# A change to a kernel

A Trainium2 kernel in Tile. Each change is traced through the code before it is run; then its result is given, and at the end why.

## The inputs

From the reference program:

~~~python
D_MODEL = 2048
BATCH = 1
SEQ = 256
DEPTH = 1
ATTN_HEADS = 16
ATTN_HEAD_DIM = D_MODEL // ATTN_HEADS
ATTN_WIDTH = ATTN_HEADS * ATTN_HEAD_DIM
DILATED_PATTERNS = ((128, 1), (512, 4), (2048, 16))
ATTN_BLOCK = 128
SSM_EXPAND = 2
SSM_INNER = SSM_EXPAND * D_MODEL
SSM_HEAD_DIM = 64
SSM_HEADS = SSM_INNER // SSM_HEAD_DIM
SSM_GROUPS = 8
SSM_STATE = 128
SSM_CONV = 4
SSM_CHUNK = 128
SSM_CONV_DIM = SSM_INNER + 2 * SSM_GROUPS * SSM_STATE
RMS_EPS = 1e-6
IN_SIZES = (ATTN_WIDTH, ATTN_WIDTH, ATTN_WIDTH, ATTN_WIDTH,
            SSM_INNER, SSM_CONV_DIM, SSM_HEADS, D_MODEL, D_MODEL)
N_IN = 4 * ATTN_WIDTH + SSM_INNER + SSM_CONV_DIM + SSM_HEADS + 2 * D_MODEL
kernel_name = 'hybrid_dilated_attn_ssd_block'
_drawn_inputs = setup_inputs
def setup_inputs(seed: int = 0) -> dict:
    key = jax.random.key(seed)
    ks = jax.random.split(key, 16)
    f32 = jnp.float32
    def dense(k, fan_in, fan_out):
        return jax.random.normal(k, (DEPTH, fan_in, fan_out), f32) * fan_in ** -0.5
    def gain(k, n):
        return 1.0 + 0.02 * jax.random.normal(k, (DEPTH, n), f32)
    x = jax.random.normal(ks[0], (BATCH, SEQ, D_MODEL), f32)
    norm_w = gain(ks[1], D_MODEL)
    w_in = dense(ks[2], D_MODEL, N_IN)
    conv_w = jax.random.normal(ks[3], (DEPTH, SSM_CONV, SSM_CONV_DIM), f32) * SSM_CONV ** -0.5
    conv_b = 0.01 * jax.random.normal(ks[4], (DEPTH, SSM_CONV_DIM), f32)
    u = jax.random.uniform(ks[5], (DEPTH, SSM_HEADS), f32)
    dt0 = jnp.exp(u * (math.log(0.1) - math.log(0.001)) + math.log(0.001))
    dt_bias = dt0 + jnp.log(-jnp.expm1(-dt0))
    a_log = jnp.log(jax.random.uniform(ks[6], (DEPTH, SSM_HEADS), f32, 1.0, 16.0))
    d_skip = gain(ks[7], SSM_HEADS)
    ssm_norm_w = gain(ks[8], SSM_INNER)
    w_attn_branch = dense(ks[9], ATTN_WIDTH, D_MODEL)
    w_ssm_branch = dense(ks[10], SSM_INNER, D_MODEL)
    w_out = dense(ks[11], D_MODEL, D_MODEL)
    final_norm_w = 1.0 + 0.02 * jax.random.normal(ks[12], (D_MODEL,), f32)
    return {'x': x, 'norm_w': norm_w, 'w_in': w_in, 'conv_w': conv_w, 'conv_b': conv_b,
            'dt_bias': dt_bias, 'a_log': a_log, 'd_skip': d_skip, 'ssm_norm_w': ssm_norm_w,
            'w_attn_branch': w_attn_branch, 'w_ssm_branch': w_ssm_branch, 'w_out': w_out,
            'final_norm_w': final_norm_w}
def setup_inputs(seed=0):
    import zlib
    import numpy as np
    out = dict(_drawn_inputs(seed))
    spreads = {}
    factors = {'norm_w': 3.446,
     'conv_b': 27.121,
     'd_skip': 64.0,
     'ssm_norm_w': 28.607,
     'final_norm_w': 8.424}
    for name, (base, spread) in spreads.items():
        noise = np.random.default_rng([zlib.crc32(name.encode()), seed]).standard_normal(out[name].shape)
        drawn = base * np.exp(spread * noise) if base else spread * noise
        out[name] = jnp.asarray(drawn.astype(out[name].dtype))
    for name, factor in factors.items():
        out[name] = (out[name] * factor).astype(out[name].dtype)
    return out
~~~

## The kernel

This version passes the check below. Parts that the changes do not touch are left out, as marked.

~~~python
from contextlib import ExitStack, nullcontext
import numpy as np
import concourse.bass as bass
import concourse.tile as tile
from concourse import mybir
from concourse._compat import with_exitstack
F32 = mybir.dt.float32
F32R = mybir.dt.float32r
AF = mybir.ActivationFunctionType
ALU = mybir.AluOpType
PSUM = bass.MemoryType.PSUM
P = 128
S = 256
D = 2048
NH = 16
INNER = 4096
GROUPS = 8
SH = 64
EPS = 1e-6
KT = D // P
UNIT = 1024
UK = 8
UB = 2
SCALE = float(P) ** -0.5
L_AHEAD = 120
M_AHEAD = 200
T_LAGS = 1, 1
W_BUFS, H_BUFS = 5, 4
N_WARM = 4
X_CUTS = ((0, 1), (1, 2), (2, 4), (4, 6), (6, 8), (8, 10))
N_FINE = 4
N_ACT_X = 1
DT_LAG, CB_LAG, TURN_LAG, GT_LAG, Y_LAG, S_LAG, M_LAG = 2, 5, 3, 2, 11, 2, 2
Y_AFTER = 0, 0
GS_BEFORE = {0: (0, 1), 4: (2,)}
A_ORDERS = {0: (0, 1, 2, 4, 3, 6, 5, 7), 2: (0, 2, 1, 4, 3, 6, 5, 7)}
V_ORDERS = {0: (0, 1, 2, 4, 3, 5, 6, 7), 2: (0, 2, 1, 4, 3, 5, 6, 7)}
G_ORDERS = {c: (0, 2, 1, 4, 3, 5, 6, 7) for c in (0, 2)}
O_LEFT = {0: {0: (0, 3), 4: (1, 5)}, 2: {}}
O_ORDERS = {0: (0, 1, 2, 4, 3, 6, 5, 7), 2: None}
RX_UNITS = {c: 16 + c for c in range(1, 8)}
NEG = -1.0e30
S_QUADS = {
    ("ssm", 0): (5, 7, 8, 10, 11, 13), ("ssm", 2): (3, 5, 7, 8, 10, 11, 13),
    ("v", 0): (2, 4, 5, 6), ("v", 2): (2, 4, 5, 6), ("ga", 0): (2, 4, 5, 6), ("ga", 2): (2, 4, 5, 6),
    ("attn", 0): (2, 4, 6), ("attn", 2): (2, 4, 6), ("out", 0): (3, 5), ("out", 2): (3, 5),
}
SX_Y = S_QUADS[("ssm", 2)]
Y_SPARE = {q: int(q in S_QUADS[("ssm", 0)] and q in S_QUADS[("ssm", 2)]) for q in SX_Y}
SX_X = (2, 4, 5, 6)
O_BEHIND = 7, 14, 15, 17
SUMS_ATT = [(t, q) for t in [(n, c) for n in ("ga", "attn", "out") for c in (0, 2)] for q in S_QUADS[t]]
ATT_QUADS = sorted({*S_QUADS[("attn", 0)], *S_QUADS[("attn", 2)]})
SUMS_SSM = [(t, q) for t in (("ssm", 0), ("ssm", 2), ("v", 0), ("v", 2)) for q in S_QUADS[t]]
SUM_UNITS = 2, 9, 16
LEFT_EVERY, ATT_EVERY = 11, 4
SUM_LAG = 3
OFF_Q, OFF_K, OFF_V, OFF_ZA = 0, D, 2 * D, 3 * D
OFF_ZS = 4 * D
OFF_X = OFF_ZS + INNER
OFF_B = OFF_X + INNER
OFF_C = OFF_B + GROUPS * P
OFF_DT = OFF_C + GROUPS * P
OFF_GA = OFF_DT + SH
OFF_GS = OFF_GA + D
def weight_plan():
    plan = []
    def cols(tag, src, off, n_kt):
        plan.append((tag, "a", src, off, n_kt, P))
    def rows(tag, src, off, n_kt):
        plan.append((tag, "b", src, off, n_kt, 512))
    def pair(tag, src, off, n_kt):
        plan.append((tag, "p", src, off, n_kt, 1024))
    plan.append((("first", 0), "m", "w_in", (OFF_B, OFF_C, OFF_X, OFF_ZS), KT, 512))
    plan.append((("dt", 0), "a", "w_in", OFF_DT, KT, SH))
    for g in range(GROUPS):
        for c in GS_BEFORE.get(g, ()):
            rows(("gs", c), "w_in", OFF_GS + c * 512, KT)
        if g > 0:
# ... lines 80 to 85 left out
    for c in (0, 2):
        pair(("ssm", c), "w_ssm_branch", c * 512, 2 * KT)
    for c in (0, 2):
        pair(("v", c), "w_in", OFF_V + c * 512, KT)
# ... lines 90 to 93 left out
    for c in (0, 2):
        pair(("ga", c), "w_in", OFF_GA + c * 512, KT)
    for c in (0, 2):
        pair(("attn", c), "w_attn_branch", c * 512, KT)
    for c in (0, 2):
        pair(("out", c), "w_out", c * 512, KT)
    return plan
PLAN = weight_plan()
FIRST = {}
N_UNITS = 0
# ... lines 104 to 106 left out
def lay_weights(mats):
    out = np.empty((N_UNITS, P, UNIT), np.float32)
    for tag, form, src, off, n_kt, w in PLAN:
        if form == "m":
            m = np.concatenate([mats[src][:, o : o + P] for o in off], axis=1)
        else:
            m = mats[src][:, off : off + w]
        uk = UNIT // w
        n = n_kt // uk
        if form == "p":
            m = m.reshape(n // 2, 2, P, 2, 512)
            for q in range(n // 2):
                f = FIRST[tag] + 2 * q
                if q in S_QUADS[tag]:
                    out[f] = np.concatenate([m[q, 0, :, 0], m[q, 1, :, 0]], axis=1)
                    out[f + 1] = np.concatenate([m[q, 0, :, 1], m[q, 1, :, 1]], axis=1)
                else:
                    out[f : f + 2] = m[q].reshape(2, P, UNIT)
            continue
        out[FIRST[tag] : FIRST[tag] + n] = m.reshape(n, uk, P, w).transpose(0, 2, 1, 3).reshape(n, P, UNIT)
    return out
N_PK = 16 + 4 * 48 + 48 + 32 + 32 + 2
def lay_params(norm_w, conv_w, conv_b, ssm_norm_w, d_skip, dt_bias, a_log):
    pk = np.zeros((P, N_PK), np.float32)
    pk[:, 0:16] = norm_w.reshape(16, P).T
    pk[:, 16:208] = conv_w.reshape(4, 48, P).transpose(2, 0, 1).reshape(P, 192)
    pk[:, 208:256] = conv_b.reshape(48, P).T
    pk[:, 256:288] = ssm_norm_w.reshape(32, P).T
    pk[:64, 288:320] = d_skip.reshape(32, 2)[:, 0][None, :]
    pk[64:, 288:320] = d_skip.reshape(32, 2)[:, 1][None, :]
    pk[:SH, 320] = dt_bias
    pk[:SH, 321] = a_log
    return pk
N_CST = 384 * 3 + 128 * 3
# ... lines 141 to 146 left out
    m2 = (dist >= 0) & (dist % 4 == 0)
# ... lines 148 to 160 left out
def hybrid_block(ctx: ExitStack, tc: tile.TileContext, wall, xt, x, pk_d, cst_d, fw_d, out):
# ... lines 162 to 164 left out
    lead = ctx.enter_context(tc.tile_pool(name="lead", bufs=1))
    big = ctx.enter_context(tc.tile_pool(name="big", bufs=1))
    stream = ctx.enter_context(tc.tile_pool(name="stream", bufs=4))
    cpool = ctx.enter_context(tc.tile_pool(name="const", bufs=1))
    dram = ctx.enter_context(tc.tile_pool(name="dram", bufs=1, space=bass.MemoryType.DRAM))
    ps = ctx.enter_context(tc.tile_pool(name="ps", bufs=1, space=PSUM))
    pk = lead.tile([P, N_PK], F32, name="pk", tag="pk")
    half = lead.tile([P, 2], F32, name="half", tag="half")
    a_neg = lead.tile([SH, 1], F32, name="a_neg", tag="a_neg")
    cw = lead.tile([P, 240], F32, name="cw", tag="cw")
    XT = big.tile([P, KT, 2 * S], F32R, name="XT", tag="xm")
    cst = cpool.tile([P, N_CST - 768], F32, name="cst", tag="cst")
# ... lines 177 to 182 left out
    def bank(tag, bufs, name):
        return ps.tile([P, 512], F32, name=name, tag=tag, bufs=bufs)
# ... lines 185 to 188 left out
    def behind_unit(n, f):
        on_unit.setdefault(n, []).append(f)
    def ring(name):
        return stream.tile([P, UNIT], F32, name=name, tag="w", bufs=W_BUFS)
    def spill(kept, key, name, src, shape):
        kept[key] = dram.tile([P, *shape], F32, name=name, tag=name)
        nc.sync.dma_start(kept[key], src)
    def sum_jobs(jobs, units, places):
        def get(tag, q, t, b11, behind):
            n = FIRST[tag] + 2 * q
            for dst, src in ((t, wall[n + 1]), (b11, wall[n, :, :512])):
                gp.tensor_copy(dst[:, 0:1], behind)
                nc.sync.dma_start(dst, src)
        def add(tag, q, t, b11, res, behind):
            gp.tensor_copy(res[:, 0:1], behind)
            ve.tensor_tensor(res[:, :512], t[:, :512], b11, ALU.subtract)
            ve.tensor_tensor(res[:, 512:], t[:, 512:], res[:, :512], ALU.subtract)
            spill(presum, (tag, q), f"t_{tag[0]}{tag[1]}_{q}", res, [UNIT])
# ... lines 207 to 210 left out
    def load(n, cuts=(0, UNIT)):
        if n not in loaded:
            loaded[n] = stream.tile([P, UNIT], F32, name=f"w{n}", tag="w", bufs=W_BUFS)
        for a, b in zip(cuts, cuts[1:]):
            nc.sync.dma_start(loaded[n][:, a:b], wall[n, :, a:b])
    def unit(n, shape):
# ... lines 217 to 219 left out
        h = stream.tile([P, UNIT], F32R, name=f"h{n}", tag="h", bufs=H_BUFS)
        l = stream.tile([P, UNIT], F32R, name=f"l{n}", tag="l", bufs=H_BUFS)
# ... lines 222 to 230 left out
    def split(src, hi, lo, scale=1.0):
        ac.activation(hi, src, AF.Copy, scale=scale)
        if isinstance(scale, float):
            ve.tensor_tensor(lo, src, hi.bitcast(F32), ALU.subtract)
        else:
            ve.scalar_tensor_tensor(lo, src, scale, hi.bitcast(F32), ALU.mult, ALU.subtract)
    def blocks(t, c):
        return [t[:, i, (c + j) * 512 : (c + j + 1) * 512] for i in range(2) for j in range(2)]
    def kt_of(t, kt):
        return t[kt // 8][:, kt % 8, :] if isinstance(t, list) else t[:, kt, :]
    def two_kts(t, q):
        t, q = (t[q // 4], q % 4) if isinstance(t, list) else (t, q)
        return t[:, 2 * q : 2 * q + 2, :]
    now = [0]
    due = []
    def after(ticks, f, inside=0):
        due.append((now[0] + ticks + inside / 2, f))
    def run_due(until):
        while True:
            ready = [d for d in due if d[0] <= until]
            if not ready:
                break
            d = min(ready, key=lambda e: e[0])
            due.remove(d)
            d[1]()
    def tick(final=False):
        now[0] += 1
        run_due(float("inf") if final else now[0])
    def gemm_a(tag, xs_of, acc=None):
        tick()
        name = f"{tag[0]}{tag[1]}"
# ... lines 262 to 272 left out
    def gemm_dt(src):
# ... lines 274 to 280 left out
        for u, tag in enumerate("hl"):
            hl = stream.tile([P, UNIT], F32R, name=f"{tag}{n}", tag=tag, bufs=H_BUFS)
# ... lines 283 to 293 left out
        return acc
    def project(tag, acc=None):
        return gemm_a(tag, lambda kt: XT[:, kt, :], acc)
    def gemm_first(tag, prepare, load_on):
        name = f"{tag[0]}{tag[1]}"
        accs = [bank("g", 4, f"ps_{name}_{j}") for j in range(4)]
        for u in range(KT // UB):
# ... lines 301 to 306 left out
            for kk in range(UB):
                kt = u * UB + kk
                m = kt_of(yT, kt)
                for j, acc in enumerate(accs):
                    js = slice(j * P, (j + 1) * P)
                    pe.matmul(acc, h[:, kk, js], m, start=(kt == 0), stop=False)
                    pe.matmul(acc[:, S:], l[:, kk, js], m[:, :S], start=False, stop=(kt == KT - 1))
        return accs
    def evac(acc, out_ap, name, scale=1.0):
        lo = ev.tile([P, S], F32, name=f"lo_{name}", tag="lo", bufs=2)
        ac.activation(lo, acc[:, S:], AF.Copy, scale=scale)
        if scale == 1.0:
            ve.tensor_tensor(out_ap, acc[:, :S], lo, ALU.add)
        else:
            ve.scalar_tensor_tensor(out_ap, acc[:, :S], scale, lo, ALU.mult, ALU.add)
    def th_tile(name):
        if ev is ssm_pool[0]:
            return ev.tile([P, S], F32, name=f"th_{name}", tag="th", bufs=2)
        return lead.tile([P, S], F32, name=f"th_{name}", tag="pk")
    def half_silu(h, out_ap, name):
        th = th_tile(name)
        ac.activation(th, h, AF.Tanh)
        ve.scalar_tensor_tensor(out_ap, th, 1.0, h, ALU.add, ALU.mult)
    def gemm_b(tag, x_of, acc="g"):
        name = f"{tag[0]}{tag[1]}"
        accs = [bank(acc, 4 if acc == "g" else 2, f"ps_{name}_{i}") for i in range(2)]
        for u in range(KT // UB):
            if u % 2 == 0:
                tick()
            h, l = unit(FIRST[tag] + u, (UB, 512))
            for kk in range(UB):
                kt = u * UB + kk
                x = x_of(kt)
                for i in range(2):
                    xh = x[:, i * P : (i + 1) * P]
                    xl = x[:, S + i * P : S + (i + 1) * P]
                    pe.matmul(accs[i], xh, h[:, kk], start=(kt == 0), stop=False)
                    pe.matmul(accs[i], xh, l[:, kk], start=False, stop=False)
                    pe.matmul(accs[i], xl, h[:, kk], start=False, stop=(kt == KT - 1))
        return accs
    def keep_left(key, x, spare, t):
        sx = t.bitcast(F32R).rearrange("p (e n s) -> p e n s", e=2, n=4)[:, :, spare:]
        turn_x(sx, t.rearrange("p (n m) -> p n m", n=2), x, spare)
        spill(lefts, key, f"sxd_{key[0]}{key[1]}", sx.bitcast(F32), [2, 4 - spare, P])
    def plain_unit(tag, q):
        return FIRST[tag] + 2 * max(n for n in range(q + 1) if n not in S_QUADS[tag])
    def new_sx(pool, bufs, spare, name):
        return pool.tile([P, 2, 4 - spare, P], F32R, name=f"sx_{name}", tag=f"sx{spare}", bufs=bufs)
    def fetch_left(kept, pool, bufs, key, x, spare, u):
        def get(behind):
            sx = new_sx(pool, bufs, spare, f"{key[0]}{key[1]}")
            gp.tensor_copy(sx[:, 0, 0, 0:1], behind)
            nc.sync.dma_start(sx.bitcast(F32), lefts[key])
            kept[key[1]] = left_parts(sx, x, spare)
        behind_unit(u, get)
    def left_parts(sx, x, spare):
        parts = [(sx[:, 0, n], sx[:, 1, n]) for n in range(4 - spare)]
        return [(x[:, 0, P:S], x[:, 0, S + P :])] + parts if spare else parts
    def turn_x(sx, temp, x, spare=0):
        a = temp[:, 0].rearrange("p (k i s) -> p k i s", k=2, i=2)
# ... lines 367 to 369 left out
        a11, a21, a12, a22 = a[:, 0, 0], a[:, 0, 1], a[:, 1, 0], a[:, 1, 1]
        ve.tensor_tensor(s[:, 0], a21, a22, ALU.add)
        ve.tensor_tensor(s[:, 1], a21, a11, ALU.subtract)
        ve.tensor_tensor(s[:, 2], s[:, 0], a11, ALU.subtract)
        ve.tensor_tensor(s[:, 3], a12, s[:, 2], ALU.subtract)
        if spare:
            split(s[:, 0], x[:, 0, P:S], x[:, 0, S + P :])
        split(s[:, spare:], sx[:, 0], sx[:, 1])
        return left_parts(sx, x, spare)
    def gemm_pair(tag, x_of, n_kt, sxs, swap, extra={}, close=1, order=None):
        name = f"{tag[0]}{tag[1]}"
        quads = S_QUADS[tag]
        n_q = n_kt // 2
        first = FIRST[tag]
        tags = ("g", "g", "g", "g"), ("m1", "m1", "m2", "m2")
        e_tags, p_tags = tags[::-1] if swap else tags
        def banks(ts, s):
            return [bank(t, 4 if t == "g" else 2, f"{s}_{name}_{n}") for n, t in enumerate(ts)]
        def triple(acc, xh, xl, h, l, start, stop):
            pe.matmul(acc, xh, h, start=start, stop=False)
            pe.matmul(acc, xh, l, start=False, stop=False)
            pe.matmul(acc, xl, h, start=False, stop=stop)
        es = banks(e_tags, "ps")
        prods = []
        order = order or range(n_q)
        seven = [q for q in order if q in quads]
        for at, q in enumerate(order):
            tick()
            for f in extra.get(q, ()):
                f()
            ks = [x_of(2 * q + k) for k in range(2)]
            a = [[(x[:, i * P : (i + 1) * P], x[:, S + i * P : S + (i + 1) * P]) for x in ks] for i in range(2)]
            n = first + 2 * q
            if q not in quads:
                ready = [] if at <= n_q - close else ready
                ready += [(a, k, *unit(n + k, (2, 512))) for k in range(2)]
                if n_q - close <= at < n_q - 1:
                    continue
                steps = [(e, i, c) for e in ready for i in range(2) for c in range(2)]
                if at == n_q - 1:
                    steps.sort(key=lambda s: s[1:])
                for e, i, c in steps:
                    ae, k, h, l = e
                    triple(
                        es[2 * i + c], *ae[i][k], h[:, c], l[:, c],
                        start=(at == 0 and k == 0), stop=(at == n_q - 1 and e is ready[-1]),
                    )
                continue
            if not prods:
                prods = banks(p_tags, "pp")
            made = (tag, q) in presum
            wa, wb = ring(f"wa{n}"), ring(f"wb{n}")
            nc.sync.dma_start(wa, wall[n])
            if made:
                wt = ring(f"wt{n}")
                nc.sync.dma_start(wt, presum[tag, q])
                nc.sync.dma_start(wb[:, 512:], wall[n + 1, :, 512:])
            else:
                wt = wb
                nc.sync.dma_start(wb, wall[n + 1])
            def hl(where, suffix, tags, bufs):
                return [
                    where.tile([P, UNIT], F32R, name=f"{t}{suffix}{n}", tag=t, bufs=bufs) for t in tags
                ]
            def part(src, h, l):
                ac.activation(h, src, AF.Copy)
                ve.tensor_tensor(l, src, h.bitcast(F32), ALU.subtract)
            two = lambda t: t.rearrange("p (k m) -> p k m", k=2)
            with tc.high_priority(L_AHEAD):
                if not made:
                    ve.tensor_tensor(wt[:, :512], wt[:, :512], wa[:, :512], ALU.subtract)
                ha, la = hl(stream, "a", "hl", H_BUFS)
                part(wa, ha, la)
                hc, lc = hl(stream, "c", "hl", H_BUFS)
                part(wb[:, 512:], hc[:, :512], lc[:, :512])
                if not made:
                    ve.tensor_tensor(wt[:, 512:], wt[:, 512:], wt[:, :512], ALU.subtract)
                t2 = wt[:, 512:].unsqueeze(1).to_broadcast([P, 2, 512])
                ve.tensor_tensor(two(wa), two(wa), t2, ALU.subtract)
                ht, lt = hl(mul, "t", ("ht", "lt"), 2)
                part(wt, ht, lt)
                hu, lu = hl(mul, "u", ("ht", "lt"), 2)
                part(wa, hu, lu)
            sx = sxs[q]
            lo, hi = slice(0, 512), slice(512, 1024)
            go, end = q == seven[0], q == seven[-1]
            for acc, x, h, l, cs, own in (
                (prods[0], a[0][0], ha, la, lo, True),
                (es[0], a[0][1], ha, la, hi, False),
                (es[1], sx[3], hc, lc, lo, False),
                (prods[1], sx[0], ht, lt, lo, True),
                (prods[2], sx[2], ht, lt, hi, True),
                (prods[3], sx[1], hu, lu, lo, True),
                (es[2], a[1][1], hu, lu, hi, False),
            ):
                triple(acc, *x, h[:, cs], l[:, cs], start=(own and go), stop=(own and end))
        return es, prods
    def fold(prods, dst):
        d11, d12, d21, d22 = dst
        p1, p5, p6, p7 = prods
        ac.activation(d11, p1, AF.Copy)
        ac.activation(d22, p5, AF.Copy)
        ve.tensor_tensor(d12, p6, d11, ALU.add)
        ve.tensor_tensor(d21, p7, d12, ALU.add)
        ve.tensor_tensor(d12, d12, d22, ALU.add)
        ve.tensor_tensor(d22, d21, d22, ALU.add)
    def gates(tag, th, src, scales=(0.5, 0.5)):
        accs = gemm_b(tag, lambda kt: kt_of(src, kt))
        for i in range(2):
            ac.activation(th[:, i, tag[1] * 512 : tag[1] * 512 + 512], accs[i], AF.Tanh, scale=scales[i])
    def rsqrt_rows(sums, n, name):
        var = lead.tile([P, 2], F32, name=f"var_{name}", tag="var", bufs=1)
        ve.tensor_scalar(var, sums, 1.0 / n, EPS, ALU.mult, ALU.add)
        r = lead.tile([P, 2], F32, name=f"r_{name}", tag="rr", bufs=1)
        gp.tensor_tensor(r, var, half, ALU.pow)
        hr = lead.tile([P, 2], F32, name=f"hr_{name}", tag="hr", bufs=1)
        ve.tensor_scalar(hr, r, 0.5, None, ALU.mult)
        return r, hr
    def spread(r, name):
        diag = ev.tile([P, S], F32, name=f"diag_{name}", tag="eh", bufs=2)
        rb = bank("m2", 2, f"rb_{name}")
        for i in range(2):
            ve.tensor_scalar(diag[:, i * P : (i + 1) * P], ident, r[:, i : i + 1], None, ALU.mult)
            pe.matmul(rb[:, i * P : (i + 1) * P], ones, diag[:, i * P : (i + 1) * P], start=True, stop=True)
        return rb
    xr = big.tile([P, KT, S], F32, name="xr", tag="yo1a")
    early = big.tile([P, 13, S], F32, name="early", tag="yo1b")
    dts, rx = early[:SH, :12, :], early[:, 12, :]
    def half_kts(name, tag):
        return big.tile([P, KT // 2, 2 * S], F32R, name=name, tag=tag)
    yT = [half_kts(f"yT{n}", f"yo0{n}") for n in "ab"]
    ssq = cpool.tile([P, 2, S], F32, name="ssq", tag="ssq")
    ve.memset(ssq, 0.0)
# ... lines 503 to 505 left out
    th_s = big.tile([P, 2, D], F32, name="th_s", tag="sgs")
    nc.sync.dma_start(pk[:, :KT], pk_d[:, :KT])
    for n, (a, b) in enumerate(X_CUTS):
        (nc.scalar if n < N_ACT_X else nc.sync).dma_start(xr[:, a:b, :], xt[:, a:b, :])
        if n < 2:
            load(0, (n * UNIT // 2, (n + 1) * UNIT // 2))
        elif n < 5:
            load(n - 1)
    ac.activation(a_neg, half[:SH, 0:1], AF.Exp)
    def split_x(kt):
        split(xr[:, kt], kt_of(yT, kt)[:, :S], kt_of(yT, kt)[:, S:], scale=pk[:, kt : kt + 1])
    def fetch(dst, src, behind):
        gp.tensor_copy(dst[:, 0:1], behind)
        nc.sync.dma_start(dst, src)
    def load_behind(n, behind):
        loaded[n] = ring(f"w{n}")
        fetch(loaded[n], wall[n], behind)
    behind_unit(0, lambda behind: load_behind(4, behind))
    def load_on(u):
        if u:
            load(u + 4)
        if u < 3:
            nc.sync.dma_start(xr[:, 2 * u + 10 : 2 * u + 12, :], xt[:, 2 * u + 10 : 2 * u + 12, :])
        if u == 3:
            nc.sync.dma_start(pk[:, KT:], pk_d[:, KT:])
    def x_block(n):
        return th_s[:, n // 2, n % 2 * D // 2 : (n % 2 + 1) * D // 2]
    def fetch_x(n, behind):
        fetch(x_block(n), x[n // 2 * P : (n // 2 + 1) * P, n % 2 * D // 2 : (n % 2 + 1) * D // 2], behind)
# ... lines 535 to 539 left out
    def later_rx(n):
        def copy(behind):
            rx_of[n] = rxs[:, n]
            gp.tensor_copy(rx_of[n][:, 0:1], behind)
            gp.tensor_copy(rx_of[n], rx)
        return copy
    def norm_x(c):
        cs = slice(2 * c, 2 * c + 2)
        r = rx_of.get(c, rx)
        ve.tensor_tensor(xr[:, cs], xr[:, cs], r.unsqueeze(1).to_broadcast([P, 2, S]), ALU.mult)
        for kt in range(2 * c, 2 * c + 2):
            split(xr[:, kt], XT[:, kt, :S], XT[:, kt, S:], scale=pk[:, kt : kt + 1])
    acum_d = dram.tile([SH, S], F32, name="acum_d", tag="acum_d")
    with tc.tile_pool(name="ssm", bufs=2) as sp:
        ev = sp
        ssm_pool.append(sp)
        for tag in ("lo", "eh", "th"):
            sp.tile([P, S], F32, name=f"first_{tag}", tag=tag, bufs=2)
        rxs = sp.tile([P, 12, S], F32, name="rxs", tag="gt", bufs=1)
        dtT = sp.tile([P, 2, SH], F32, name="dtT", tag="dtT", bufs=1)
        acT = sp.tile([P, 2, SH], F32, name="acT", tag="acT", bufs=1)
        crT = sp.tile([P, SH], F32, name="crT", tag="crT", bufs=1)
        part = sp.tile([P, 4], F32, name="part", tag="part", bufs=1)
        sums = sp.tile([P, 2], F32, name="sums", tag="sums", bufs=1)
        sp.tile([P, 16], F32, name="line_s", tag="line", bufs=1)
        def dt_sum(acc):
            hx, lx = dts[:, 6, :], dts[:, 7, :]
            ac.activation(hx, acc[:SH, S:], AF.Copy)
            ac.activation(lx, acc[SH:, :S], AF.Copy)
            ve.tensor_tensor(hx, acc[:SH, :S], hx, ALU.add)
            ve.tensor_tensor(hx, hx, lx, ALU.add)
        def dt_chain():
            used = []
            def tmp():
                used.append(0)
                return dts[:, len(used) - 1, :]
# ... lines 576 to 600 left out
        def dt_turn(dt, ac_t):
            tp = bank("m1", 2, "dt_tp")
            for i, src in enumerate((dt, ac_t)):
                for c in range(2):
                    o = (2 * i + c) * SH
                    pe.transpose(tp[:, o : o + SH], src[:, c * P : (c + 1) * P], ident[:SH, :SH])
            ve.tensor_copy(dtT, tp[:, 0:128].rearrange("p (c h) -> p c h", c=2))
            ve.tensor_copy(acT, tp[:, 128:256].rearrange("p (c h) -> p c h", c=2))
            lastb = bank("m2", 2, "lastb")
            pe.matmul(lastb[:, :SH], sel, acT[:, 0], start=True, stop=True)
            ve.tensor_tensor(crT, lastb[:, :SH], acT[:, 0], ALU.subtract)
        def collect(acc, name):
            raw = sp.tile([P, 260], F32, name=f"raw_{name}", tag="raw", bufs=3)
            gp.memset(raw[:, 0:4], 0.0)
            evac(acc, raw[:, 4:], name)
            return raw
        def conv(raw, ct, out_ap, name, late=False):
            if late:
                ve.tensor_tensor(raw[:, 4:], raw[:, 4:], rx_of[7], ALU.mult)
            h = ev.tile([P, S], F32, name=f"cv_{name}", tag="eh", bufs=2)
            ac.activation(h, raw[:, 4:], AF.Identity, scale=cw[:, 144 + ct : 145 + ct], bias=cw[:, 192 + ct : 193 + ct])
            for k in range(3):
                ve.scalar_tensor_tensor(
                    h, raw[:, 1 + k : 1 + k + S], cw[:, 48 * k + ct : 48 * k + ct + 1], h, ALU.mult, ALU.add
                )
            half_silu(h, out_ap, name)
        def make_cb(g, bt, ct_, cb):
            p = bank("m1", 2, f"cbp{g}")
            pe.matmul(p[:, :S], bt[:, :P], ct_, start=True, stop=True)
            pe.matmul(p[:, S : S + P], bt[:, P:], ct_[:, P:], start=True, stop=True)
            ve.tensor_tensor(cb, p[:, :384], mask3, ALU.mult)
        def decays(g, i, cb, state):
            if i == 0:
                state["gt"] = sp.tile([P, 8, 384], F32, name=f"gt{g}", tag="gt", bufs=1)
            t = 4 * g + i
            acb = sp.tile([P, 2, S], F32, name=f"acb{t}", tag="acb", bufs=1)
# ... lines 637 to 651 left out
        def turn(g, state):
            state["xdt"] = sp.tile([P, 2, 2, 4, 64], F32, name=f"xdt{g}", tag="xdt", bufs=1)
# ... lines 654 to 684 left out
        def gather(u, yp, xs, zs):
            if True:
                y1 = sp.tile([P, 2, S], F32, name=f"y1_{u}", tag="y1", bufs=1)
# ... lines 688 to 700 left out
        def new_group(g):
            return (
                sp.tile([P, S], F32, name=f"bt{g}", tag="bt", bufs=1),
                sp.tile([P, S], F32, name=f"ct{g}", tag="ct", bufs=1),
                sp.tile([P, 384], F32, name=f"cb{g}", tag="cb", bufs=2),
            )
        def new_pair(u, name):
            return sp.tile([P, 2, S], F32, name=f"{name}{u}", tag=name, bufs=4)
# ... lines 709 to 716 left out
        def find_r():
            for n in range(4):
                ac.activation(x_block(n), x_block(n), AF.Square, accum_out=part[:, n : n + 1])
            ve.tensor_tensor(sums, part[:, 0:4:2], part[:, 1:4:2], ALU.add)
            r, hr = rsqrt_rows(sums, D, "x")
            hr_x.extend(hr[:, i : i + 1] for i in range(2))
            ve.tensor_copy(rx, spread(r, "x")[:, :S])
            ve.tensor_scalar(cw, pk[:, 16:256], 0.5, None, ALU.mult)
        def finish_z0():
            ve.tensor_tensor(zh0, zh0, rx_of[7], ALU.mult)
            half_silu(zh0, zh0, "z0")
# ... lines 728 to 740 left out
        for c in GS_BEFORE[0]:
            gates(("gs", c), th_s, yT, hr_x)
        sums_at = big.tile([P, 4, UNIT], F32, name="sums_at", tag="yo1b")
        at = sums_at[:, 3]
# ... lines 745 to 749 left out
        def left_x(q, behind):
            gp.tensor_copy(at[:, 0:1], behind)
            keep_left(("x", q), two_kts(XT, q), 0, at)
        for n, q in enumerate(SX_X):
            behind_unit(begin + 3 + n * LEFT_EVERY, lambda behind, q=q: left_x(q, behind))
        for g in range(GROUPS):
            if g:
                for c in GS_BEFORE.get(g, ()):
                    gates(("gs", c), th_s, XT)
                group = new_group(g)
                conv(collect(project(("B", g)), f"B{g}"), 32 + g, group[0], f"B{g}")
                conv(collect(project(("C", g)), f"C{g}"), 40 + g, group[1], f"C{g}")
                after(CB_LAG, lambda a=(g, *group): make_cb(*a), 1)
            cb = group[2]
            state = {"xs": [first["xs"]], "zs": [first["zs"]]} if g == 0 else {"xs": [], "zs": []}
            for t in range(max(4 * g, 1), 4 * g + 4):
                u, i = divmod(t, 2)
# ... lines 767 to 769 left out
                if t % 4 == 3:
                    gate = 4 * len(GS_BEFORE.get(g + 1, ()))
                    after(TURN_LAG + gate * 3 // 4, lambda a=(g, state): turn(*a))
                    y_lag = Y_LAG + gate
                    for k in range(4):
                        after(GT_LAG + k if k < 3 else y_lag - 2, lambda a=(g, k, cb, state): decays(*a))
                    after(y_lag, lambda a=(g, state): scan(*a), 1)
                    for q in (2 * g, 2 * g + 1):
                        if q in SX_Y:
                            after(
                                y_lag + 2 + Y_AFTER[1] + q % 2 * 3,
                                lambda q=q, g=g: keep_left(
                                    ("y", q), two_kts(yT, q), Y_SPARE[q], at if g < 6 else ring(f"sxt_y{q}")
                                ),
                            )
# ... lines 785 to 788 left out
                zh = ev.tile([P, S], F32, name=f"zh{t}", tag="eh", bufs=2)
                evac(acc, zh, f"z{t}", scale=0.5)
                half_silu(zh, state["zs"][-1][:, i], f"z{t}")
        gates(("gs", 3), th_s, XT)
        tick(final=True)
    mul = ctx.enter_context(tc.tile_pool(name="mul", bufs=1))
    def scale_gate():
        tot = bank("m1", 2, "tot_y")
        for i in range(2):
            for n in range(2):
                pe.matmul(
                    tot[:, 2 * i : 2 * i + 2], ssq[:, n, i * P : (i + 1) * P], ones[:, 0:2],
                    start=(n == 0), stop=(n == 1),
                )
        _, hr = rsqrt_rows(tot[:, 0:4:2], INNER, "y")
        for i in range(2):
            ac.activation(th_s[:, i], th_s[:, i], AF.Identity, scale=hr[:, i : i + 1], bias=hr[:, i : i + 1])
    xk = ctx.enter_context(tc.tile_pool(name="xk", bufs=1))
    sx_of_x = {}
    for n, q in enumerate(SX_X[:1]):
        fetch_left(sx_of_x, xk, 1, ("x", q), two_kts(XT, q), 0, FIRST[("ssm", 2)] + 24 + 4 * n)
    with tc.tile_pool(name="xp", bufs=1) as xp:
        sxs = {}
        for q in SX_Y:
            fetch_left(sxs, xp, sum(s == Y_SPARE[q] for s in Y_SPARE.values()), ("y", q), two_kts(yT, q), Y_SPARE[q], plain_unit(("ssm", 0), q - 3 if q in S_QUADS[("ssm", 0)] else 12))
        for c in (0, 2):
            es, prods = gemm_pair(
                ("ssm", c), lambda kt: kt_of(yT, kt), 2 * KT, sxs, c == 2, {} if c else {2: [scale_gate]}
            )
            tmp = [mul.tile([P, UNIT], F32, name=f"tmp_{t}{c}", tag=t, bufs=2) for t in ("ht", "lt")]
            dst = [t[:, n * 512 : n * 512 + 512] for t in tmp for n in range(2)]
            fold(prods, dst)
            for d, e, g in zip(dst, es, blocks(th_s, c)):
                ve.tensor_tensor(d, e, d, ALU.add)
                ve.tensor_tensor(g, g, d, ALU.mult)
    def open_gate(c, es, prods):
        dst = blocks(th_a, c)
        fold(prods, dst)
        for d, e in zip(dst, es):
            ve.tensor_tensor(d, e, d, ALU.add)
            ac.activation(d, d, AF.Tanh, scale=0.5)
    vt = big.tile([P, 2, D], F32, name="vt", tag="yo1a")
    th_a = big.tile([P, 2, D], F32, name="th_a", tag="yo1b")
    xl = ctx.enter_context(tc.tile_pool(name="xl", bufs=1))
    dc = xl.tile([P, 768], F32, name="dc", tag="dc")
    dist_c, count_c = dc[:, :384], dc[:, 384:]
    behind_unit(FIRST[("v", 2)] + 1, lambda behind: fetch(dc, cst_d[:, :768], behind))
    if True:
        for n, q in enumerate(SX_X[1:]):
            fetch_left(sx_of_x, xl, len(SX_X) - 1, ("x", q), two_kts(XT, q), 0, FIRST[("v", 0)] + 1 + n)
        for c in (0, 2):
            es, prods = gemm_pair(("v", c), lambda kt: XT[:, kt, :], KT, sx_of_x, c == 2, order=V_ORDERS[c])
            dst = blocks(vt, c)
            fold(prods, dst)
            for d, e in zip(dst, es):
                ve.tensor_tensor(d, e, d, ALU.add)
    sx_of_o = {}
    with tc.tile_pool(name="att", bufs=2) as ap:
        ev = ap
        oaT = [half_kts("oaTa", "yo0a")]
        def scores(h, q, k, p):
            sps = bank("m1", 2, f"sps{h}")
            pe.matmul(sps[:, :P], q[:, :P], k[:, :P], start=True, stop=True)
            pe.matmul(sps[:, P:384], q[:, P:], k, start=True, stop=True)
            t = cpool.tile([P, 384], F32, name=f"t{h}", tag="ssq")
            slope = 2.0 ** (-8.0 * (h + 1) / NH)
            ve.scalar_tensor_tensor(t, dist_c, slope / SCALE, sps[:, :384], ALU.mult, ALU.add)
            st = ap.tile([P, 8], F32, name=f"st{h}", tag="st", bufs=1)
            parts = ((0, P), (P, 384))
            for i, (a, b) in enumerate(parts):
                ve.tensor_reduce(st[:, i : i + 1], t[:, a:b], mybir.AxisListType.X, ALU.max)
            ve.tensor_scalar(st[:, 2:4], st[:, 0:2], -SCALE, None, ALU.mult)
            for i, (a, b) in enumerate(parts):
                ac.activation(p[:, a:b], t[:, a:b], AF.Exp, scale=SCALE, bias=st[:, 2 + i : 3 + i])
# ... lines 863 to 868 left out
            for i, (a, b) in enumerate(parts):
                ve.tensor_scalar(p[:, a:b], p[:, a:b], st[:, 6 + i : 7 + i], None, ALU.mult)
        def turn_p(h, p, pT):
            tps = bank("m1", 2, f"ptp{h}")
            for i in range(3):
                pe.transpose(tps[:, i * P : (i + 1) * P], p[:, i * P : (i + 1) * P], ident)
            ac.activation(pT, tps[:, :384], AF.Copy)
        def mix(h, pT, za):
            ops = bank("m2", 2, f"ops{h}")
            o = za
            hs = slice(h * P, (h + 1) * P)
            pe.matmul(ops[:, :S], vt[:, 0, hs], pT[:, :S], start=True, stop=False)
            pe.matmul(ops[:, P:S], vt[:, 1, hs], pT[:, S:384], start=False, stop=True)
            ve.tensor_tensor(o, ops[:, :S], za, ALU.mult)
            if h == 8:
                oaT.append(half_kts("oaTb", "yo0b"))
            split(o, kt_of(oaT, h)[:, :S], kt_of(oaT, h)[:, S:])
            q = h // 2
            if h % 2 == 1 and q in ATT_QUADS:
                keep_left(("o", q), two_kts(oaT, q), 0, mul.tile([P, UNIT], F32, name=f"sxt_o{q}", tag="ht", bufs=2))
# ... lines 889 to 895 left out
        for h in range(NH):
            q, k = (ap.tile([P, S], F32, name=f"{n}T{h}", tag=f"{n}T", bufs=2) for n in "qk")
            for n, d in (("q", q), ("k", k)):
                evac(project((n, h)), d, f"{n}{h}")
            p = ap.tile([P, 384], F32, name=f"p{h}", tag="p", bufs=2)
            pT = ap.tile([P, 384], F32, name=f"pT{h}", tag="pT", bufs=1)
            za = ap.tile([P, S], F32, name=f"za{h}", tag="za", bufs=3)
            after(S_LAG + (6, 4, 2)[max(h - 13, 0)], lambda a=(h, pT, za): mix(*a))
            after(S_LAG + (3 if h < 15 else 1), lambda a=(h, p, pT): turn_p(*a))
            after(S_LAG + (h == 0), lambda a=(h, q, k, p): scores(*a))
            zh = ev.tile([P, S], F32, name=f"zah{h}", tag="eh", bufs=2)
            evac(project(("za", h)), zh, f"za{h}", scale=0.5)
            half_silu(zh, za, f"za{h}")
        for n, q in enumerate(ATT_QUADS):
            fetch_left(
                sx_of_o, xl if n else xk, max(1, n and len(SX_X) - 1), ("o", q), two_kts(oaT, q), 0, FIRST[("ga", 2)] + O_BEHIND[n]
            )
        for c in (0, 2):
            es, prods = gemm_pair(("ga", c), lambda kt: XT[:, kt, :], KT, sx_of_x, c == 2, order=G_ORDERS[c])
            open_gate(c, es, prods)
        tick(final=True)
    with tc.tile_pool(name="fin", bufs=2) as fp:
        fin = vt
        def turn_m(c, pair, b):
            tp = bank(b, 4 if b == "g" else 2, f"mtp{c}{pair}")
            for kk in range(2):
                for i in range(2):
                    o = c * 512 + (2 * pair + kk) * P
                    pe.transpose(tp[:, kk * S + i * P : kk * S + (i + 1) * P], th_s[:, i, o : o + P], ident)
            ks = slice(4 * c + 2 * pair, 4 * c + 2 * pair + 2)
            split(tp.rearrange("p (k s) -> p k s", k=2), mT[:, ks, :S], mT[:, ks, S:])
        def merge(c, i, acc):
            cs = slice(c * 512, (c + 1) * 512)
            ta, ts = th_a[:, i, cs], th_s[:, i, cs]
            ve.scalar_tensor_tensor(ta, ta, 1.0, acc, ALU.add, ALU.mult)
            ve.scalar_tensor_tensor(ts, ta, 0.5, ts, ALU.mult, ALU.add)
        def attend(c):
            es, prods = gemm_pair(("attn", c), lambda kt: kt_of(oaT, kt), KT, sx_of_o, c == 2, order=A_ORDERS[c])
            dst = blocks(vt, c)
            with tc.high_priority(M_AHEAD) if c else nullcontext():
                fold(prods, dst)
                for n in (0, 2, 1, 3):
                    ve.tensor_tensor(dst[n], es[n], dst[n], ALU.add)
                    merge(c + n % 2, n // 2, dst[n])
        attend(0)
        mT = big.tile([P, KT, 2 * S], F32R, name="mT", tag="xm")
        for n in range(4):
            after(T_LAGS[n // 2], lambda a=(n // 2, n % 2, "g"): turn_m(*a))
        attend(2)
        for n in range(4):
            after(M_LAG + 1 + n // 2, lambda a=(2 + n // 2, n % 2, ("m1", "m2")[n % 2]): turn_m(*a))
        for n in range(4):
            i, cs = n // 2, slice(n % 2 * UNIT, (n % 2 + 1) * UNIT)
            behind_unit(
                FIRST[("out", 0)] + (1, 3, 5, 8)[n],
                lambda behind, i=i, cs=cs: fetch(fin[:, i, cs], x[i * P : (i + 1) * P, cs], behind),
            )
        fw = big.tile([P, D], F32, name="fw", tag="yo0b")
        behind_unit(FIRST[("out", 0)] + 12, lambda behind: fetch(fw, fw_d.partition_broadcast(P), behind))
        fs = fp.tile([P, 2, 64], F32, name="fs", tag="fs", bufs=1)
        spare = big.tile([P, 8, 512], F32, name="spare", tag="yo0a")
        sxs = {}
        def left_m(n, q):
            both = int(q in S_QUADS[("out", 0)])
            sxs[q] = turn_x(new_sx(fp, 1 + both, both, f"m{q}"), spare[:, 4 + 2 * n : 6 + 2 * n], two_kts(mT, q), both)
        for c0 in (0, 2):
            es, prods = gemm_pair(
                ("out", c0), lambda kt: mT[:, kt, :], KT, sxs, c0 == 2,
                {q: [lambda a=a: left_m(*a)] for q, a in O_LEFT[c0].items()},
                2 if c0 else 1, O_ORDERS[c0],
            )
            fold(prods, [spare[:, n] for n in range(4)])
            for i in range(2):
                fc = fin[:, i, c0 * 512 : c0 * 512 + 1024]
                ve.tensor_tensor(fc, fc, spare[:, 2 * i : 2 * i + 2].rearrange("p n m -> p (n m)"), ALU.add)
            for i in range(2):
                f = fs[:, i, :8]
                for c, acc in zip((c0, c0 + 1), es[2 * i : 2 * i + 2]):
                    cs = slice(c * 512, (c + 1) * 512)
                    y = fp.tile([P, 512], F32, name=f"y{c}{i}", tag="y", bufs=2)
                    ve.tensor_tensor(y, fin[:, i, cs], acc, ALU.add)
                    ac.activation(acc, y, AF.Square, scale=float(D) ** -0.5, accum_out=f[:, c : c + 1])
                    ve.tensor_tensor(fin[:, i, cs], y, fw[:, cs], ALU.mult)
                    if c == 2:
                        gp.tensor_tensor(f[:, 4:5], f[:, 0:1], f[:, 1:2], ALU.add)
                        gp.tensor_tensor(f[:, 4:5], f[:, 4:5], f[:, 2:3], ALU.add)
                        gp.tensor_scalar(f[:, 5:6], f[:, 4:5], EPS, None, ALU.add)
                    if c == 3:
                        gp.tensor_tensor(f[:, 6:7], f[:, 3:4], f[:, 5:6], ALU.add)
                        gp.tensor_tensor(f[:, 7:8], f[:, 6:7], half[:, 0:1], ALU.pow)
        for i in range(2):
            r = fs[:, i, 7:8]
            for c in range(4):
                cs = slice(c * 512, (c + 1) * 512)
                if c == 0 or (c == 3 and i == 0):
                    ac.activation(fin[:, i, cs], fin[:, i, cs], AF.Copy, scale=r)
                else:
                    ve.tensor_scalar(fin[:, i, cs], fin[:, i, cs], r, None, ALU.mult)
                queue = nc.scalar if c % 2 == 0 else nc.sync
                queue.dma_start(out[i * P : (i + 1) * P, cs], fin[:, i, cs])
def kernel(x, norm_w, w_in, conv_w, conv_b, dt_bias, a_log, d_skip, ssm_norm_w,
           w_attn_branch, w_ssm_branch, w_out, final_norm_w):
# ... lines 998 to 1007 left out
    arrays = {
        "wall": lay_weights(mats),
        "xt": np.ascontiguousarray(x2.T.reshape(KT, P, S).transpose(1, 0, 2)),
        "x": x2,
# ... lines 1012 to 1016 left out
    args = [
        nc.dram_tensor(f"in_{n}", a.shape, mybir.dt.from_np(a.dtype), kind="ExternalInput").ap()
        for n, a in arrays.items()
    ]
    out = nc.dram_tensor("out_0", (S, D), F32, kind="ExternalOutput").ap()
# ... lines 1022 to 1026 left out
~~~

## The check

Each version is built for the chip and then run in the instruction-level simulator with its race detector on. The run must end, and the outputs must be finite and agree with the reference within bounds. A version can fail by a data race, a semaphore race, a deadlock, NaN or inf, wrong values, a read of memory that it has not written, or a refusal by the build. The simulator fills memory that was never written with NaN and refuses most reads of bytes that still belong to an earlier tile. Tile gives a tile its slot at its first write; tiles of one tag take their slots in the order in which the code first writes them, while other ready work may be reordered; a deadlock over slots is found when the kernel is built.

## Change 1, to the kernel above

~~~diff
--- before.py
+++ after.py
@@ -55,6 +55,8 @@
 SUM_UNITS = 2, 9, 16
 LEFT_EVERY, ATT_EVERY = 11, 4
 SUM_LAG = 3
+ROOM_SSM = 4
+GA_TICKS = 9
 OFF_Q, OFF_K, OFF_V, OFF_ZA = 0, D, 2 * D, 3 * D
 OFF_ZS = 4 * D
 OFF_X = OFF_ZS + INNER
@@ -376,7 +378,8 @@
             split(s[:, 0], x[:, 0, P:S], x[:, 0, S + P :])
         split(s[:, spare:], sx[:, 0], sx[:, 1])
         return left_parts(sx, x, spare)
-    def gemm_pair(tag, x_of, n_kt, sxs, swap, extra={}, close=1, order=None):
+    seats = {}
+    def gemm_pair(tag, x_of, n_kt, sxs, swap, extra={}, close=1, order=None, room={}):
         name = f"{tag[0]}{tag[1]}"
         quads = S_QUADS[tag]
         n_q = n_kt // 2
@@ -418,15 +421,22 @@
             if not prods:
                 prods = banks(p_tags, "pp")
             made = (tag, q) in presum
-            wa, wb = ring(f"wa{n}"), ring(f"wb{n}")
+            def place(kind):
+                if not room.get(kind):
+                    t = ring(f"{kind}{n}")
+                    return t[:, 512:] if kind == "wc" else t
+                seats[kind] = seats.get(kind, -1) + 1
+                return room[kind][seats[kind] % len(room[kind])]
+            wa = ring(f"wa{n}")
             nc.sync.dma_start(wa, wall[n])
             if made:
-                wt = ring(f"wt{n}")
+                wt, wc = place("wt"), place("wc")
                 nc.sync.dma_start(wt, presum[tag, q])
-                nc.sync.dma_start(wb[:, 512:], wall[n + 1, :, 512:])
+                nc.sync.dma_start(wc, wall[n + 1, :, 512:])
             else:
-                wt = wb
-                nc.sync.dma_start(wb, wall[n + 1])
+                wt = ring(f"wb{n}")
+                wc = wt[:, 512:]
+                nc.sync.dma_start(wt, wall[n + 1])
             def hl(where, suffix, tags, bufs):
                 return [
                     where.tile([P, UNIT], F32R, name=f"{t}{suffix}{n}", tag=t, bufs=bufs) for t in tags
@@ -441,7 +451,7 @@
                 ha, la = hl(stream, "a", "hl", H_BUFS)
                 part(wa, ha, la)
                 hc, lc = hl(stream, "c", "hl", H_BUFS)
-                part(wb[:, 512:], hc[:, :512], lc[:, :512])
+                part(wc, hc[:, :512], lc[:, :512])
                 if not made:
                     ve.tensor_tensor(wt[:, 512:], wt[:, 512:], wt[:, :512], ALU.subtract)
                 t2 = wt[:, 512:].unsqueeze(1).to_broadcast([P, 2, 512])
@@ -807,13 +817,21 @@
     sx_of_x = {}
     for n, q in enumerate(SX_X[:1]):
         fetch_left(sx_of_x, xk, 1, ("x", q), two_kts(XT, q), 0, FIRST[("ssm", 2)] + 24 + 4 * n)
+    def room_of(t, n_wt, n_wc):
+        t = t.rearrange("p (n m) -> p n m", m=512)
+        return {
+            "wt": [t[:, 2 * n : 2 * n + 2].rearrange("p n m -> p (n m)") for n in range(n_wt)],
+            "wc": [t[:, 2 * n_wt + n] for n in range(n_wc)],
+        }
     with tc.tile_pool(name="xp", bufs=1) as xp:
         sxs = {}
+        ssm_room = room_of(xp.tile([P, ROOM_SSM * 512], F32, name="room_s", tag="room"), 0, ROOM_SSM)
         for q in SX_Y:
             fetch_left(sxs, xp, sum(s == Y_SPARE[q] for s in Y_SPARE.values()), ("y", q), two_kts(yT, q), Y_SPARE[q], plain_unit(("ssm", 0), q - 3 if q in S_QUADS[("ssm", 0)] else 12))
         for c in (0, 2):
             es, prods = gemm_pair(
-                ("ssm", c), lambda kt: kt_of(yT, kt), 2 * KT, sxs, c == 2, {} if c else {2: [scale_gate]}
+                ("ssm", c), lambda kt: kt_of(yT, kt), 2 * KT, sxs, c == 2, {} if c else {2: [scale_gate]},
+                room=ssm_room,
             )
             tmp = [mul.tile([P, UNIT], F32, name=f"tmp_{t}{c}", tag=t, bufs=2) for t in ("ht", "lt")]
             dst = [t[:, n * 512 : n * 512 + 512] for t in tmp for n in range(2)]
@@ -833,11 +851,14 @@
     dc = xl.tile([P, 768], F32, name="dc", tag="dc")
     dist_c, count_c = dc[:, :384], dc[:, 384:]
     behind_unit(FIRST[("v", 2)] + 1, lambda behind: fetch(dc, cst_d[:, :768], behind))
+    room = room_of(big.tile([P, 6 * 512], F32, name="room_v", tag="yo0a"), 2, 2)
     if True:
         for n, q in enumerate(SX_X[1:]):
             fetch_left(sx_of_x, xl, len(SX_X) - 1, ("x", q), two_kts(XT, q), 0, FIRST[("v", 0)] + 1 + n)
         for c in (0, 2):
-            es, prods = gemm_pair(("v", c), lambda kt: XT[:, kt, :], KT, sx_of_x, c == 2, order=V_ORDERS[c])
+            es, prods = gemm_pair(
+                ("v", c), lambda kt: XT[:, kt, :], KT, sx_of_x, c == 2, order=V_ORDERS[c], room=room
+            )
             dst = blocks(vt, c)
             fold(prods, dst)
             for d, e in zip(dst, es):
@@ -910,12 +931,20 @@
             fetch_left(
                 sx_of_o, xl if n else xk, max(1, n and len(SX_X) - 1), ("o", q), two_kts(oaT, q), 0, FIRST[("ga", 2)] + O_BEHIND[n]
             )
+        room = {}
+        def room_g():
+            room.update(room_of(big.tile([P, 6 * 512], F32, name="room_g", tag="yo1a"), 2, 2))
+        after(GA_TICKS, room_g)
         for c in (0, 2):
-            es, prods = gemm_pair(("ga", c), lambda kt: XT[:, kt, :], KT, sx_of_x, c == 2, order=G_ORDERS[c])
+            es, prods = gemm_pair(
+                ("ga", c), lambda kt: XT[:, kt, :], KT, sx_of_x, c == 2, order=G_ORDERS[c], room=room
+            )
             open_gate(c, es, prods)
         tick(final=True)
     with tc.tile_pool(name="fin", bufs=2) as fp:
-        fin = vt
+        fin = big.tile([P, 2, D], F32, name="fin", tag="yo1a")
+        mT = big.tile([P, KT, 2 * S], F32R, name="mT", tag="xm")
+        room = room_of(mT[:, 10:].rearrange("p n m -> p (n m)").bitcast(F32), 2, 2)
         def turn_m(c, pair, b):
             tp = bank(b, 4 if b == "g" else 2, f"mtp{c}{pair}")
             for kk in range(2):
@@ -930,15 +959,16 @@
             ve.scalar_tensor_tensor(ta, ta, 1.0, acc, ALU.add, ALU.mult)
             ve.scalar_tensor_tensor(ts, ta, 0.5, ts, ALU.mult, ALU.add)
         def attend(c):
-            es, prods = gemm_pair(("attn", c), lambda kt: kt_of(oaT, kt), KT, sx_of_o, c == 2, order=A_ORDERS[c])
-            dst = blocks(vt, c)
+            es, prods = gemm_pair(
+                ("attn", c), lambda kt: kt_of(oaT, kt), KT, sx_of_o, c == 2, order=A_ORDERS[c]
+            )
+            dst = blocks(fin, c)
             with tc.high_priority(M_AHEAD) if c else nullcontext():
                 fold(prods, dst)
                 for n in (0, 2, 1, 3):
                     ve.tensor_tensor(dst[n], es[n], dst[n], ALU.add)
                     merge(c + n % 2, n // 2, dst[n])
         attend(0)
-        mT = big.tile([P, KT, 2 * S], F32R, name="mT", tag="xm")
         for n in range(4):
             after(T_LAGS[n // 2], lambda a=(n // 2, n % 2, "g"): turn_m(*a))
         attend(2)
@@ -954,6 +984,7 @@
         behind_unit(FIRST[("out", 0)] + 12, lambda behind: fetch(fw, fw_d.partition_broadcast(P), behind))
         fs = fp.tile([P, 2, 64], F32, name="fs", tag="fs", bufs=1)
         spare = big.tile([P, 8, 512], F32, name="spare", tag="yo0a")
+        out_room = room_of(big.tile([P, 6 * 512], F32, name="room_o", tag="yo1b"), 2, 2)
         sxs = {}
         def left_m(n, q):
             both = int(q in S_QUADS[("out", 0)])
@@ -962,7 +993,7 @@
             es, prods = gemm_pair(
                 ("out", c0), lambda kt: mT[:, kt, :], KT, sxs, c0 == 2,
                 {q: [lambda a=a: left_m(*a)] for q, a in O_LEFT[c0].items()},
-                2 if c0 else 1, O_ORDERS[c0],
+                2 if c0 else 1, O_ORDERS[c0], out_room,
             )
             fold(prods, [spare[:, n] for n in range(4)])
             for i in range(2):
~~~

### Trace

1. The hunks, in order.
 - Constants `ROOM_SSM = 4` and `GA_TICKS = 9` are added.
 - `gemm_pair` gains `room`, and a shared dict `seats` is added.
 - When `made`, `wb` disappears. `wt` and `wc` come from `place`, either a ring slot of tag "w" or a view of a room tile. When not made, `wt` is ring `wb{n}` and `wc` is its upper half.
 - `part(wb[:, 512:], ...)` becomes `part(wc, ...)`.
 - `room_of` is added, with `room_s` in pool `xp`, [P, 2048] F32, holding four "wc" seats.
 - `room_v` in tag yo0a, [P, 3072], is used by ("v", c).
 - `room_g` in tag yo1a is made by `after(9, ...)` and used by ("ga", c).
 - `fin` becomes a tile of its own in yo1a. `mT` is created before `attend(0)`, and `room` is bound over `mT[:, 10:]`.
 - `attend` is reflowed and uses `fin` instead of `vt`.
 - `room_o` in yo1b is passed to ("out", c0).

2. Seat arithmetic. With `room_of(t, 0, 4)`, "wt" is an empty list and "wc" is `t[:, 0]` to `t[:, 3]`, four blocks of 512 that fill 2048 columns. With `room_of(t, 2, 2)`, "wt" takes blocks 0-1 and 2-3 and "wc" takes blocks 4 and 5, which is all of 3072. No two seats overlap and none leaves the tile. For ssm, `not room.get("wt")` is true for the empty list, so `wt` stays a ring tile. `seats` persists across phases, but the index is taken `% len(room[kind])`, so it stays in 0..1 or 0..3.

3. Who writes the seat bytes before they are read? `nc.sync.dma_start(wt, presum[tag, q])` writes all 1024 columns and `nc.sync.dma_start(wc, wall[n + 1, :, 512:])` writes all 512. The readers are `part(wc, ...)`, `t2`, and `part(wt, ht, lt)`. For the not-made case, `ve.tensor_tensor(wt[:, :512], ...)` needs the b12 data in `wt`, and `dma_start(wt, wall[n + 1])` brings it under the new name. The lower half of the old `wb` was never loaded when `made`, and nothing reads it now either. Closed.

4. Reuse of a seat, by hand for ssm 0, assuming every quad is in `presum` (lines 207-210 and 745-749 are left out). Quads 5, 7, 8, 10 take seats 0, 1, 2, 3; quad 11 takes seat 0 again. Its DMA overwrites what quad 5's `part` read. Does anything order them? All seats are views of one Tile tile, and Tile records write-after-read through the access history, so the DMA waits on the ScalarE and VectorE reads of quad 5. Quad 13 takes seat 1. The first made quad of ssm 2, quad 3, takes seat 2, last read by quad 8. In v 0, quads 2, 4, 5, 6 alternate over two "wt" and two "wc" seats under the same rule.

5. Can this wait cycle? The `wt` DMA of the second-next quad waits for compute on a quad whose `wa`, `wt` and `wc` DMAs were issued before it on the same queue. That compute needs h/l and ht/lt slots, freed by matmuls of earlier quads. The ring now takes two slots per made quad in ssm and one in v, against three before, so no new ring demand arises. Every edge points backwards in code order.

6. Space in `xp`, in bytes per partition.
 - big: xm 32768 + five tags of 16384 = 114688.
 - stream: 5·4096 + 4·4096 + 4·4096 = 53248.
 - const: 3072 + 2048 = 5120. lead, padded: about 2432.
 - `mul` 16384, `xk` 4096, making 195968.
 - `xp`: `Y_SPARE` is 0 only for q=3, so 4096 + 6·3072 = 22528, giving 218496. With `room_s` (8192) it is 226688.

 This is above the roughly 208 KiB the Trainium skill's SBUF page calls usable after the DMA scratch, and the old total of 218496 was too. The constant has to be resolved against the passing code.

7. Resolution: the passing attention phase holds the same 195968, then `xl` with 3·4096 + 3072 = 15360, then `att` with q/k 4096, p 3072, pT 1536, za 3072, st 32, and lo and eh 4096 together, about 15904. That is 227232. The version that passes therefore already reaches a higher peak than 226688, and the full 224 KiB is 229376. The new xp peak lies under a total the build accepts. `room_v`, `room_g` and `room_o` are 12288 bytes in 16384-byte slots, and `fin` is exactly 16384.

8. `room_v` in yo0a. The earlier holder is `yT[0]`, whose last readers are `kt_of(yT, kt)` in the ssm products, all emitted before the v phase. `xs` for v come from `XT` and `sx_of_x`. The next holder, `oaTa`, is first written in `mix(0)`, emitted after v 2. First writes in code order are yT, room_v, oaTa, spare. No early overwrite and no reversed order.

9. `room_g` in yo1a after `vt`. Is every read of `vt` emitted before the room's first write? `mix(15)` is due `S_LAG + 2` = 4 ticks after its registration, `mix(14)` 6 and `mix(13)` 8, all registered inside the head loop. `room_g` is due 9 ticks after the loop. `run_due` takes the smallest due time first, so every `mix` precedes it. ga 0 ticks 8 times with `room` empty, so its made quads use ring slots, `wc` being `t[:, 512:]`. Tick 9 is the first trip of ga 2, q=0; the second trip, q=2, is the first quad and finds the updated dict. The same dict object was passed, so the update is seen.

10. Could the closure update the wrong `room`? `room` is rebound only in the `fin` block, after `tick(final=True)`, so `room_g` has already run on the intended dict.

11. `fin` in yo1a follows `room_g`, whose last reads are ga 2's. `fold(prods, dst)` writes all four blocks of `blocks(fin, c)` before the adds and merges read them. In the out phase the four `fetch` calls cover i = 0, 1 and both halves of 2048, so `fc` reads fetched x. No remaining line expects old `vt` contents in `fin`.

12. `mT` moved earlier. Its creation writes nothing; its slot comes at the first write in `turn_m`, after XT's last reads in ga 2. Does the room over `mT[:, 10:]` collide with those writes? `attend` calls `gemm_pair` without `room`, so these views are never accessed. The bitcast is between 4-byte types and the shape is 6·512 = 3072.

13. `room_o` in yo1b follows `th_a`, last read and written in `merge` of `attend(2)`. Its first DMA is at out 0's quad 3. The merge needs only attn data loaded earlier, so the wait ends. Out 0 has quads 3 and 5 and takes one seat each, and out 2 reuses them behind recorded reads. `spare` is in yo0a, separate.

14. Operands: the room views are SBUF, unit step, starting at partition 0, and are used as DMA destinations and as ScalarE and VectorE inputs. The in-place `two(wa)` work is unchanged. No PSUM bank or accumulation flag changes.

15. Weighing: no fault follows from the printed lines. The riskiest new access is the `room_g` DMA into yo1a, previously `vt`; it is closed by `after(GA_TICKS, room_g)` falling due after all `mix` calls. The remaining risk is space in `xp`, which step 7 bounds by the attention peak, and the left-out sum-job places. The forecast is that the version passes.

Verdict before the run: it passes the check (chance of passing: 86 in 100).

### Result

The version passed the check.

## Why change 1 passed

A near version deadlocked:

~~~text
DeadlockException: Deadlock detected!
Tile room_g_11737 (needed by I-11741, InstDMACopy from kernel.py::435) is waiting for a slot of tag 'yo1a' of pool 'big' (bufs=1); all of that tag's slots are held by vt_7772.
Tile room_o_12928 (needed by I-13140, InstDMACopy from kernel.py::435) is waiting for a slot of tag 'yo1b' of pool 'big' (bufs=1); all of that tag's slots are held by th_a_7773.
Tile ops15_11615 (needed by I-11616, InstMatmult from kernel.py::901) is waiting for a slot of tag 'm2' of pool 'ps' (bufs=2); all of that tag's slots are held by pp_ga0_2_11569, pp_ga0_3_11570.
[cut]
~~~

From that version to this one:

~~~diff
--- before.py
+++ after.py
@@ -57,5 +57,5 @@
 SUM_LAG = 3
 ROOM_SSM = 4
-GA_TICKS = 6
+GA_TICKS = 9
 OFF_Q, OFF_K, OFF_V, OFF_ZA = 0, D, 2 * D, 3 * D
 OFF_ZS = 4 * D
~~~

The easiest place to break is `room_g` in tag `yo1a`, the slot of `vt`, which `mix` still reads. `mix` for h=15 falls due 3 ticks after the head loop: `S_LAG` + 2 = 4, less the one tick of the `za` projection. The ga 0 quad q=2 runs on tick 2 and gives both `m2` slots to `pp_ga0_2` and `pp_ga0_3`, which are free only after ga 0's `fold`. So `ops15`, written on tick 3 in code order, has to wait for that fold, and `vt` stays held as long.

With `GA_TICKS = 6`, `room_g` appears on ga 0's sixth trip, q=5, a quad. Its DMA waits for `vt`, `vt` for `ops15`, `ops15` for the fold, and the fold for that quad. The message names the holders in this chain: `vt_7772` in the one `yo1a` slot and the `pp_ga0` pair in the two `m2` slots. The link through the fold comes from the code, and `room_o` behind `th_a` is likely downstream.

`GA_TICKS = 9` keeps the room empty for all eight trips of ga 0, so those quads use ring tiles. The first room DMA belongs to ga 2, emitted after ga 0's `fold`. That fold frees `m2`, `ops15` runs and `vt` is released. The slot rule (first write takes it, one tag in code order) is the check's own statement.

On a chip. No chip run of this version is shown, and a pass in the simulator leaves that open.

The trace in hindsight. The forecast was right, but its closing reason is insufficient. Step 15 says the access is "closed by `after(GA_TICKS, room_g)` falling due after all `mix` calls". With 6 the room also falls due after them: the last three `mix` calls are due 1, 2 and 3 ticks after the loop, and that version deadlocked. What closes it is that ga 0's `fold` precedes the first room DMA. Step 9 has the needed fact, "ga 0 ticks 8 times with `room` empty", but draws only emission order from it and never looks at the `m2` slots. Step 5's "Every edge points backwards in code order" does not hold for the kernel: `ops15` waits on a later fold. The pass settles the space doubt of steps 6 and 7. The left-out sum-job lines stayed unseen.

To carry over. When a new tile takes over a slot whose last reader is deferred, check which PSUM slots that reader itself waits for and whether the work that frees them needs the new tile; emission after the reader is not enough.
